# A change to a kernel

A Trainium2 kernel in Tile. Each change is traced through the code before it is run; then its result is given, and at the end why.

## The inputs

From the reference program:

~~~python
D_MODEL = 1024
BATCH = 1
SEQ = 1024
DEPTH = 2
DEC_BATCH = 8
DEC_SEQ = 4
PAST_LEN = 8192
PAGE_SIZE = 128
N_AB_LAYERS = (DEPTH + 1) // 2
N_C_LAYERS = DEPTH // 2
S5_WIDTH = D_MODEL // 2
S5_GROUP_CH = 16
S5_GROUPS = S5_WIDTH // S5_GROUP_CH
S5_STATE = 64
RET_HEADS = 4
RET_DK = (D_MODEL // 2) // RET_HEADS
RET_DV = RET_DK
RET_QK = RET_HEADS * RET_DK
RET_WIDTH = RET_HEADS * RET_DV
RET_CHUNK = 128
HG_EXPAND = 128
HG_HEADS = D_MODEL // HG_EXPAND
HG_DK = HG_EXPAND
HG_DV = D_MODEL // HG_HEADS
HG_QF = HG_HEADS * HG_DK
HG_WIDTH = HG_HEADS * HG_DV
HG_CHUNK = 16
D_FF = 2816
CONV_W = 3
AB_IN = S5_WIDTH + 2 * RET_QK + 2 * RET_WIDTH
C_IN = 2 * HG_QF + 2 * HG_WIDTH
NORM_EPS = 1e-6
ROPE_BASE = 10000.0
kernel_name = 'hybrid_s5_retention_hgrn2_convffn_step'
F32 = jnp.float32
~~~

The reference program's inputs, by name, type and shape:

~~~text
x_prompt: float32 [1, 1024, 1024]
x_sample: float32 [8, 4, 1024]
state_s5_re: float32 [1, 8, 32, 64]
state_s5_im: float32 [1, 8, 32, 64]
state_ret: float32 [1, 8, 4, 128, 128]
state_hgrn: float32 [1, 8, 8, 128, 128]
state_ffn_conv: float32 [2, 8, 2, 2816]
pos_sample: int32 [8]
norm_mix: float32 [2, 1024]
norm_ffn: float32 [2, 1024]
norm_final: float32 [1024]
w_in_ab: float32 [1, 1024, 2560]
s5_lam_re: float32 [1, 32, 64]
s5_lam_im: float32 [1, 32, 64]
s5_log_dt: float32 [1, 32]
s5_b_re: float32 [1, 32, 64, 16]
s5_b_im: float32 [1, 32, 64, 16]
s5_c_re: float32 [1, 32, 16, 64]
s5_c_im: float32 [1, 32, 16, 64]
s5_d: float32 [1, 32, 16]
s5_glu_w: float32 [1, 512, 512]
s5_glu_b: float32 [1, 512]
w_out_ab: float32 [1, 1024, 1024]
w_in_c: float32 [1, 1024, 4096]
hg_lb_logits: float32 [2, 1024]
hg_norm_w: float32 [1, 128]
w_out_c: float32 [1, 1024, 1024]
ffn_w_gate: float32 [2, 1024, 2816]
ffn_w_up: float32 [2, 1024, 2816]
ffn_conv_w: float32 [2, 3, 2816]
ffn_conv_b: float32 [2, 2816]
ffn_w_down: float32 [2, 2816, 1024]
~~~

## The kernel

This version passes the check below. Parts that the changes do not touch are left out, as marked.

~~~python
import math
from contextlib import ExitStack
import numpy as np
import concourse.bass as bass
import concourse.tile as tile
from concourse import mybir
from concourse._compat import with_exitstack
F32 = mybir.dt.float32
F32R = mybir.dt.float32r
I32 = mybir.dt.int32
U8 = mybir.dt.uint8
AF = mybir.ActivationFunctionType
OP = mybir.AluOpType
PSUM = bass.MemoryType.PSUM
DRAM = bass.MemoryType.DRAM
D = 1024
SEQ = 1024
NB, TS = 8, 4
NS = NB * TS
NT = SEQ + NS
# ... lines 21 to 26 left out
GROUPS = [list(range(a, b)) for a, b in zip(_CUTS, _CUTS[1:])]
RH, HH = 4, 8
SG, SH, SP, ST = 32, 16, 64, 8
# ... lines 30 to 32 left out
VEC = {}
# ... lines 34 to 40 stand in the diff
     "g0": 0.434, "g1": 0.492, "x": 1.483, "put": 1.269, "rot": 2.927, "setA": 0, "setB": 9, "set0": 1, "set": 2, "y": 3.5, "ret0": 9.684, "hgA": 9.0, "hgB": 12.0, "lagL": 1.07, "lagM": 1.05, "fL": 0.697, "fM": 0.7, "ret": 6.74, "retL": 5.178, "hgL": 8.0,
     "c1": 0.6, "c2": 0.5, "c3": 0.78, "c4": 0.3, "c5": 0.25, "t0": 3.8}
def _layout(table, items):
    at = 0
    for name, n in items:
        table[name] = (at, at + n)
# ... lines 47 to 53 left out
def _pieces(x, bits):
    out = []
    for b in bits:
        m, e = math.frexp(x)
        p = math.ldexp(math.floor(m * 2 ** b), e - b)
# ... lines 59 to 74 stand in the diff
        self.side = []
        self.seq = 0
        self.base = None
        self.now = 0.0
        self.table = None
# ... lines 80 to 90 left out
        self.sacc = self.const.tile([128, NT], F32, name="sacc")
# ... lines 92 to 95 left out
    def v(self, name, i=None):
        a, b = VEC[name]
        return self.vec[:, a:b] if i is None else self.vec[:, a + i:a + i + 1]
# ... lines 99 to 105 left out
    def misc(self, shape=(128, 512)):
        return self.psp.tile(list(shape), F32, tag="misc", name=self.nm("misc"), bufs=8 - ACC)
# ... lines 108 to 110 left out
        assert name not in self.held, name
        self.held.add(name)
    def free(self, name):
        self.held.remove(name)
# ... lines 115 to 117 left out
            def __init__(self, eng):
                self.eng = eng
            def __getattr__(self, name):
                return lambda *a, **k: ops.append(lambda: getattr(self.eng, name)(*a, **k))
        class Core:
            vector, scalar, gpsimd, sync = (Engine(e) for e in (nc.vector, nc.scalar, nc.gpsimd, nc.sync))
# ... lines 124 to 133 left out
    def job(self, fn, ap=None, n=1024):
        self.jobs.append((fn, ap, n))
    def fetch(self, ap, n, rows=False):
# ... lines 137 to 143 left out
        for c in range(0, n, 512):
# ... lines 145 to 147 left out
            eng = self.lo_eng[min(c // 512, len(self.lo_eng) - 1)]
            def conv(raw=raw, s=s, eng=eng):
                nc.scalar.activation(hi[:, s], raw, AF.Copy)
# ... lines 151 to 176 stand in the diff
        got, nxt = {}, 0
        def begin():
            nonlocal nxt
            if nxt < len(wj):
                got[wj[nxt]] = self.fetch(jobs[wj[nxt]][1], jobs[wj[nxt]][2])
                nxt += 1
                return got[wj[nxt - 1]][1]
            return []
# ... lines 185 to 187 left out
        self.begin, self.drain = begin, drain
        for i, (fn, ap, n) in enumerate(jobs):
# ... lines 190 to 202 left out
    def mm1(self, ps, w, act, k, o, c0, c1, first, last, passes=range(3)):
        hi, lo = w
# ... lines 205 to 216 left out
        for ci in chunks:
# ... lines 218 to 222 left out
    def split(self, src, c0, c1, pair, scale=None, defer=0.0):
        nc = self.nc
        hi, lo = pair
# ... lines 226 to 252 left out
    def stats_done(self, c0, c1, more=()):
        sq = self.sacc[:, c0:c1]
        self.stats_rest(c0, c1, self.rms1(self.ones_d, sq, [sq, *more]))
# ... lines 256 to 262 left out
        hi, lo = (self.tmp(s, F32R)[:, :n] for s in ("nh", "nl"))
# ... lines 264 to 274 left out
        self.table = "log"
# ... lines 276 to 280 left out
        self.table = None
        self.nc.scalar.activation(*a, **k)
    def rms2(self, a):
        self.nc.scalar.activation(a, a, AF.Exp, scale=-0.5)
# ... lines 285 to 289 left out
    def prep_chunk(self, k, src, c0, c1, hx, wname, eng=None):
        defer = 0.0 if eng else P["prep"]
        if wname is not None:
            if k not in hx:
                hx[k] = (self.row("hh", F32R), self.row("hl", F32R))
# ... lines 295 to 301 stand in the diff
        nc.vector.tensor_scalar(out, out, MAGIC, None, OP.subtract)
# ... lines 303 to 327 left out
        src = a
# ... lines 329 to 343 left out
    def layer0(self):
        tc, nc, I, O = self.tc, self.nc, self.I, self.O
        es = ExitStack()
        hx, yret = {}, {}
        self.uD = [self.dram.tile([128, ST * 136], F32, name=f"uD{r}") for r in range(4)]
# ... lines 349 to 354 stand in the diff
            self.s5 = es.enter_context(tc.tile_pool(name="s5p", bufs=1))
# ... lines 356 to 453 left out
        def u_work(rt):
            t = P[f"x0{rt}"] + P["x"] * 2 * rt - 3.0 * max(rt - 1, 0)
            x1, x2 = P["x1"] + P["e1"] * (rt == 0), P["x2"] + P["e2"] * (rt == 0)
            for i in range(2):
# ... lines 458 to 470 stand in the diff
            us = self.row("us")
            self.u_tile(w, hx, us, range(len(CH)))
            self.u_store(us, rt)
            u_work(rt)
# ... lines 475 to 482 stand in the diff
            eng = nc.vector if h >= P["qrV"] else nc.gpsimd
            self.job(lambda w, R=R, eng=eng: self.rot_tile(w, hx, R, "q", eng), I["w_ab"][4 + h])
# ... lines 485 to 487 left out
        gy, gs, ys, X, hn = {}, {}, {}, {}, {}
        def open2():
# ... lines 490 to 493 left out
            self.pp = es2.enter_context(tc.tile_pool(name="ppA2", bufs=16, reuse_waits="tile"))
# ... lines 495 to 510 left out
        def gelu(r, yl):
            self.lut(gy[r][:, :SEQ].rearrange("p (c j) -> p j c", j=ST),
                                 yl[:, :SEQ].rearrange("p (j c) -> p j c", j=ST), AF.Gelu_apprx_tanh)
            self.lut(gy[r][:, SEQ:].rearrange("p (b t) -> p t b", t=TS),
                                 yl[:, SEQ:].rearrange("p (t b) -> p t b", t=TS), AF.Gelu_apprx_tanh)
            self.at(P["g1"], lambda: self.split(gy[r], 0, NT, gs[r]))
# ... lines 517 to 523 stand in the diff
# ... lines 524 to 558 left out
        by = lambda t, b, j: t.rearrange(f"p ({b} j) -> p j {b}", j=j)
# ... lines 560 to 566 left out
        for dst, src, _ in self.u_views(us, ps, c0, c1):
# ... lines 568 to 571 left out
    def u_evac(self, us, ps, c0, c1, raw=False, eng=None):
        for dst, src, r in self.u_views(us, ps, c0, c1):
# ... lines 574 to 586 left out
        self.sall = sp.tile([128, SG, 137], F32, name="sall")
        self.xs = sp.tile([128, SG, NB], F32, name="s_xs")
        nc.gpsimd.memset(self.sall[:, :, 8:9], 0.0)
        self.zb = []
# ... lines 591 to 601 left out
        lo, hi = slice(0, 64), slice(64, 128)
# ... lines 603 to 651 left out
    def s5_inputs(self):
# ... lines 653 to 677 left out
        lo, hi = slice(0, 64), slice(64, 128)
        nc.vector.tensor_scalar(self.nfi, fi, -1.0, None, OP.mult)
        nc.vector.tensor_copy(self.fis[lo], self.nfi[lo])
        nc.vector.tensor_copy(self.fis[hi], fi[hi])
        nc.vector.tensor_scalar(self.frs[lo], fr[lo], -1.0, None, OP.mult)
# ... lines 683 to 688 stand in the diff
        src = self.uD[u // 2][64 * (u % 2):64 * (u % 2) + 64].rearrange("(g h) c -> h g c", h=SH)
        for j in range(ST):
            o = 0 if j < 4 else 8
# ... lines 692 to 697 stand in the diff
    def bst(self, bc, g, n, out, f1, f2, swap):
        nc = self.nc
        x1, x2 = (1, 0) if swap else (0, 1)
# ... lines 701 to 712 left out
    def s5_x(self, u, t, dt, x1, x2):
        nc = self.nc
        ld = {}
        def pair(p):
            bc = ld["bc"]
            g = 4 * u + 2 * p
            b1 = self.s5.tile([128, 2, SH], F32, tag="b1", name=self.nm("b1"), bufs=2)
            b2 = self.s5.tile([128, 2, SH], F32, tag="b2", name=self.nm("b2"), bufs=2)
            self.bst(bc, g, 2, b1, self.fr, self.fis, False)
            self.bst(bc, g, 2, b2, self.frs, self.nfi, True)
            va, vb = self.tmp("va"), self.tmp("vb")
            va4 = va[:, :256].rearrange("p (g j h) -> p g j h", g=2, h=SH)
            vb4 = vb[:, :256].rearrange("p (g j h) -> p g j h", g=2, h=SH)
            for i in range(2):
                sh = [128, ST, SH]
                nc.gpsimd.tensor_tensor(va4[:, i], b1[:, i, None, :].to_broadcast(sh),
                                        self.ar[:, g + i, 7::-1][:, :, None].to_broadcast(sh), OP.mult)
# ... lines 730 to 736 stand in the diff
            pt = self.misc()
            vt = self.tmp("vt")
# ... lines 739 to 746 stand in the diff
            for i in range(2):
                nc.tensor.matmul(px[:, 136 * i:136 * i + 136], vt[:, 128 * i:128 * i + 128],
                                 ut[:, 2 * p + i, 8:144], start=True, stop=True)
            pv = px[:, :272].rearrange("p (g c) -> p g c", g=2)
# ... lines 751 to 759 stand in the diff
        half = [64] + shape[1:]
        eng.tensor_tensor(t2[hi], s[lo], ms[lo].to_broadcast(half), OP.mult)
# ... lines 762 to 773 left out
    def s5_within(self, g, n, j):
        assert "powers" not in self.held and self.xdone >= (g + n) // 2 and self.wdone.get(g, 0) == j - 1
        self.wdone[g] = j
        x = self.s5_blocks(g, n)
        sh = [128, n, 16]
        t = [self.tmp("s_t")[:, :16 * n].rearrange("p (g b) -> p g b", b=16) for i in range(2)]
        G = slice(g, g + n)
        self.s5_mac(self.nc.vector, x[:, :, :, j], x[:, :, :, j - 1], self.mr[:, G, 0:1], self.ms[:, G, 0:1], sh, t,
                    self.nc.gpsimd if P["wi"] else None)
    def s5_carry(self, b):
        assert list(self.wdone.values()) == [7] * 4 and self.cdone == b - 1
        self.cdone = b
        x = self.s5_blocks(0, SG)
        t = [self.tmp("s_t")[:, :SG] for i in range(2)]
        self.s5_mac(self.nc.vector, x[:, :, b, 7], x[:, :, b - 1, 7], self.mr[:, :, 7], self.ms[:, :, 7], [128, SG], t)
        if b == 15:
            f = self.s5.tile([128, SG], F32, name="s_fin", tag="s_dt")
            self.nc.gpsimd.tensor_copy(f, self.sall[:, :, 136])
            self.put(self.O["s5p"], f)
# ... lines 793 to 798 left out
        lo, hi = slice(0, 64), slice(64, 128)
# ... lines 800 to 808 left out
    def s5_y(self, u, t, dt):
        nc, sp = self.nc, self.s5
        ld = {}
        def pair(p):
# ... lines 813 to 825 left out
            for i in range(2):
# ... lines 827 to 832 left out
# ... lines 833 to 839 stand in the diff
            pt = self.misc()
            for i in range(2):
                o = 128 * i
                nc.tensor.matmul(pt[:, o:o + 128], bz3[:, i, 16:144], ca3[:, i, 16:144], start=True, stop=False)
                nc.tensor.matmul(pt[:, o:o + 128], bz3[:, i, 0:128], ca3[:, i, 0:128], start=False, stop=True)
            p3 = pt[:, :256].rearrange("p (g c) -> p g c", g=2)
# ... lines 846 to 852 stand in the diff
                ld["yt"] = sp.tile([128, 4, 136], F32, tag="ysh", name=self.nm("ysh"), bufs=1)
            ut, yt = ld["ut"], ld["yt"]
            py = self.misc()
            for i in range(2):
                o = 136 * i
                nc.tensor.matmul(py[:, o:o + 136], ca3[:, i, 32:160], self.sall[:, g + i, 0:136],
# ... lines 859 to 864 stand in the diff
            if p == 1:
# ... lines 866 to 874 stand in the diff
        nc.sync.dma_start(self.ct[:, :SEQ], self.I["rot"][0])
# ... lines 876 to 887 left out
    def rot_tile(self, w, hx, R, name, eng):
        nc = self.nc
        dst = self.row("qr")
        R[name] = dst
# ... lines 892 to 898 stand in the diff
            nc.vector.tensor_tensor(t[:, :n], t[:, :n], self.st[:, c0:c1], OP.mult)
            eng.tensor_tensor(dst[:, c0:c1], dst[:, c0:c1], t[:, :n], OP.add)
# ... lines 901 to 906 stand in the diff
        def evac(ci, ps, c0, c1):
# ... lines 908 to 914 stand in the diff
            for b in range(nb):
                nc.tensor.transpose(pt[:, 128 * b:128 * b + 128], t[:, 128 * b:128 * b + 128], self.ident)
            if c1 > SEQ:
# ... lines 918 to 925 stand in the diff
        for hf in range(2):
            S = self.hp.tile([128, 4, 128], F32, tag="half", name=self.nm("sst"))
# ... lines 928 to 932 left out
        self.vm = hp.tile([128, 4, 128], F32R, tag="vm", name=self.nm("vm"), bufs=1)
        self.vss = hp.tile([96, 128], F32R, tag="vss", name=self.nm("vss"), bufs=1)
# ... lines 935 to 981 left out
    def retention(self, h, R, yret, span):
        nc = self.nc
        o = yret[h] = self.row("yr")
# ... lines 985 to 990 stand in the diff
        sc = slice(SEQ, NT)
        R["S"] = None
        st = {}
        def first(n):
            c = slice(128 * n, 128 * n + 128)
            ps = self.misc()
            nc.tensor.matmul(ps[:, 0:128], k[:, c], q[:, c], start=True, stop=True)
            nc.tensor.transpose(ps[:, 128:256], k[:, c], self.ident)
            sT = self.hp.tile([128, 128], F32, tag="sT", name=self.nm("sT"), bufs=3)
            kt = self.hp.tile([128, 128], F32, tag="kt", name=self.nm("kt"), bufs=3)
            nc.vector.tensor_tensor(sT, ps[:, 0:128], dec, OP.mult)
            nc.scalar.activation(kt, ps[:, 128:256], AF.Copy, scale=self.c("kdec", h))
            qd = None
            if n:
# ... lines 1005 to 1012 stand in the diff
            nc.tensor.matmul(po[:, 0:128], vt[:, n], sT, start=True, stop=S is None)
            if S is not None:
                nc.tensor.matmul(po[:, 0:128], S, qd, start=False, stop=True)
            S2 = self.hp.tile([128, 128], F32, tag="S", name=self.nm("S"))
            if S is None:
                nc.vector.tensor_copy(S2, po[:, 128:256])
            else:
# ... lines 1020 to 1025 stand in the diff
            st["ld"] = self.sample_load(self.I["st_ret"][h])
        def sample1():
# ... lines 1028 to 1030 left out
            sT = self.hp.tile([128, 128], F32, tag="sT", name=self.nm("sT"), bufs=3)
            qd = self.hp.tile([128, 128], F32, tag="qd", name=self.nm("qd"), bufs=3)
# ... lines 1033 to 1043 left out
        def sample3(hf):
            sT, qd, ks = st["s"]
            self.sample_kv(st["ld"][hf], hf, ks, float(gam ** TS), self.O["ret"][h][:, 1:9], qd, st["po"])
            if hf:
# ... lines 1048 to 1061 stand in the diff
            c0, c1 = CH[ci]
# ... lines 1063 to 1069 left out
        def scale(ci):
# ... lines 1071 to 1073 left out
            if wcol is None:
# ... lines 1075 to 1088 stand in the diff
            nc.gpsimd.tensor_tensor(y[:, c0:c1], y[:, c0:c1], t[:, :n], OP.mult)
            if pair is not None:
                self.split(y[:, c0:c1], c0, c1, pair)
        self.dense(w, hx, evac)
    def ffn(self, l, X, hx, wname, X_dst):
        tc, nc, I, O = self.tc, self.nc, self.I, self.O
# ... lines 1095 to 1173 left out
        def down_out(w):
# ... lines 1175 to 1177 left out
            def more():
                if len(W) < len(aps):
                    w, todo = self.fetch(aps[len(W)], 1024, rows=True)
                    W.append(w)
                    self.at(0.35 if len(W) == 2 else 0.8, lambda: (self.drain(todo), more()))
            more()
            T = {}
            for ci, (c0, c1) in enumerate(CH):
# ... lines 1186 to 1207 left out
                self.at(P["fin"], lambda c0=c0, c1=c1, extra=extra, wx=wx: (
                    self.stats_done(c0, c1, extra), self.drain(wx)))
# ... lines 1210 to 1227 left out
    def layer1(self, hx, xD):
        tc, nc, I, O = self.tc, self.nc, self.I, self.O
        es = ExitStack()
# ... lines 1231 to 1236 stand in the diff
            hp = self.hp
# ... lines 1238 to 1268 left out
            self.sTs = hp.tile([NS, NS], F32, tag="sTs", name="sTs", bufs=1)
            nc.gpsimd.memset(self.sTs, 0.0)
            self.nst = 0
            self.sample_setup()
# ... lines 1273 to 1278 stand in the diff
                nc.vector.tensor_tensor(q[:, c0:c1], ps, self.rstd[:, c0:c1], OP.mult)
# ... lines 1280 to 1291 left out
        X, hn, ys = {}, {}, {}
        def open2():
# ... lines 1294 to 1297 left out
            self.pp = es2.enter_context(tc.tile_pool(name="ppC2", bufs=16, reuse_waits="tile"))
            for h in range(HH):
                ys[h] = tuple(self.pp.tile([128, NT], F32R, tag="p", name=self.nm("ys")) for _ in range(2))
# ... lines 1301 to 1309 stand in the diff
            if h >= LAG:
# ... lines 1311 to 1341 left out
    def hgrn(self, h, R, o, span):
# ... lines 1343 to 1346 left out
        C = {}
# ... lines 1348 to 1350 left out
        def prep(ci):
# ... lines 1352 to 1359 left out
            for a, b, s in segs:
                f0v, dv, zv = (t[:, a:b].rearrange("p (b s) -> p b s", s=s) for t in (f0, d1, z))
# ... lines 1362 to 1367 stand in the diff
                             (P["c5"], lambda: level(ci, n, np_, c0, c1, 64)), (P["c4"], lambda: kfin(ci, n))])
# ... lines 1369 to 1396 left out
        def level(ci, n, np_, c0, c1, s):
# ... lines 1398 to 1414 left out
            if s == 64:
                V.tensor_tensor(d["qf"][:, :n], q, F[:, :n], OP.mult)
# ... lines 1417 to 1422 stand in the diff
        st = {}
# ... lines 1424 to 1446 left out
        def first(nn):
            ci, i = divmod(nn, 3)
            qm, km, lv, qf, kf, F = parts(ci)
            c = slice(128 * i, 128 * i + 128)
            p1 = self.misc()
            nc.tensor.matmul(p1[:, 0:128], km[:, c], qm[:, c], start=True, stop=True)
            nc.tensor.transpose(p1[:, 128:256], kf[:, c], self.ident)
            if i != 1:
                levels(ci, i, 2 if i == 0 else 1, p1)
            sT, slot = slot_of(nn)
            V.copy_predicated(sT, self.mdiag, p1[:, 0:128])
# ... lines 1458 to 1468 stand in the diff
            nc.tensor.matmul(p2[:, 128:256], kt, vt[:, nn], start=True, stop=True)
# ... lines 1470 to 1472 left out
            S2 = hp.tile([128, 128], F32, tag="S", name=self.nm("S"))
            if St is None:
                V.tensor_copy(S2, p2[:, 128:256])
            else:
# ... lines 1477 to 1482 stand in the diff
        def sample0():
# ... lines 1484 to 1499 left out
        def sample3(hf):
            qm, km, lv, qf, kf, F = parts(2)
            dk = F[:, ss].rearrange("p (b t) -> p b t", t=TS)[:, :, TS - 1]
            self.sample_kv(st["ld"][hf], hf, st["s"], dk, self.O["hg"][h][:, 1:9], qm[:, ss], st["po"])
            if hf:
                nc.scalar.activation(o[:, SEQ:NT], st["po"][:, 0:NS], AF.Copy)
# ... lines 1506 to 1520 stand in the diff
# ... lines 1521 to 1538 left out
    sc = 128.0 ** -0.5
# ... lines 1540 to 1549 left out
    ok = (b[None, :] == b[:, None]) & (ds >= 0)
# ... lines 1551 to 1563 left out
    rot = np.stack([np.concatenate([np.cos(ang)] * 2), np.concatenate([-np.sin(ang), np.sin(ang)])]).astype(f)
# ... lines 1565 to 1590 left out
    cr, ci = (a[n][0].transpose(2, 0, 1) for n in ("s5_c_re", "s5_c_im"))
    bc = np.stack([np.concatenate(p) for p in ((br, bi), (bi, br), (cr, ci), (ci, cr))], 1)
# ... lines 1593 to 1599 left out
    A["w_ab"] = _wtiles(a["w_in_ab"][0])
# ... lines 1601 to 1603 left out
    A["w_c"] = _wtiles(a["w_in_c"][0])
# ... lines 1605 to 1620 left out
    s5p = r["s5p"].reshape(2, SP, SG).transpose(0, 2, 1)
# ... lines 1622 to 1631 left out
def kernel(**inputs):
# ... lines 1633 to 1635 left out
    arrays, I, O = {}, {}, {}
    for name, a in _arrays({k: np.asarray(v) for k, v in inputs.items()}).items():
        arrays[f"in_{name}_dram"] = a
        I[name] = nc.dram_tensor(f"in_{name}_dram", a.shape, mybir.dt.from_np(a.dtype), kind="ExternalInput").ap()
    for name, shape in _OUTS.items():
        O[name] = nc.dram_tensor(f"out_{name}_dram", shape, F32, kind="ExternalOutput").ap()
# ... lines 1642 to 1653 left out
~~~

## The check

Each version is built for the chip and then run in the instruction-level simulator with its race detector on. The run must end, and the outputs must be finite and agree with the reference within bounds. A version can fail by a data race, a semaphore race, a deadlock, NaN or inf, wrong values, a read of memory that it has not written, or a refusal by the build. The simulator fills memory that was never written with NaN and refuses most reads of bytes that still belong to an earlier tile. Tile gives a tile its slot at its first write; tiles of one tag take their slots in the order in which the code first writes them, while other ready work may be reordered; a deadlock over slots is found when the kernel is built.

## Change 1, to the kernel above

~~~diff
--- before.py
+++ after.py
@@ -34,7 +34,7 @@
 CST = {}
 TPA, TPC, LAG, TICK = 10, 23, 5, 1
 ACC = 4
-P = {"uP": 25, "qrV": 4, "loA": 3, "spV": 2, "wi": 0, "en2": 0, "stats": 1.281, "prep": 0.508, "fin": 0.8, "n1A": 1.101, "n1C": 1.0, "n2A": 0.386, "n2C": 0.45, "n3A": 0.501, "n3C": 0.375, "n4A": 0.558, "n4C": 0.78, "nsA": 0.429, "nsC": 0.339,
+P = {"slack": 100.0, "live": 3, "uP": 25, "qrV": 4, "loA": 3, "spV": 2, "wi": 0, "en2": 0, "stats": 1.281, "prep": 0.508, "fin": 0.8, "n1A": 1.101, "n1C": 1.0, "n2A": 0.386, "n2C": 0.45, "n3A": 0.501, "n3C": 0.375, "n4A": 0.558, "n4C": 0.78, "nsA": 0.429, "nsC": 0.339,
      "vtA": 1.138, "vtC": 0.9, "lagA": 1.151, "lagC": 1.05, "kvA": 1.213, "kvC": 1.3,
      "x1": 1.6, "x2": 1.4, "y1": 1.552, "y2": 1.273,
      "f0": 0.1, "x00": 0.604, "x01": 0.303, "x02": 0.446, "x03": 0.3, "e1": -0.169, "e2": -0.006, "w0": 0.325, "w": 0.274, "sm": 0.432, "ca": 0.308, "ys": 0.020, "r0": 1.195, "rs": 5.046, "h0": 0.1, "hs": 6.5,
@@ -59,16 +59,106 @@
         out.append(p)
         x -= p
     return out + [x]
+class Ahead:
+    PER = {"vector": (75.0, 1.045, 70.0), "scalar": (110.0, 0.9, 60.0), "gpsimd": (150.0, 2.2, 60.0)}
+    LATE = {"tensor": 190.0, "vector": 60.0, "scalar": 60.0, "gpsimd": 60.0, "sync": 0.0}
+    SLOW = {"reciprocal": 6.1, "tensor_tensor_scan": 2.1}
+    def __init__(self):
+        self.at = {"tensor": 0.0, "vector": 0.0, "scalar": 0.0, "gpsimd": 0.0, "sync": 0.0}
+        self.wr, self.rd = {}, {}
+        self.port = {"vector": [], "gpsimd": []}
+    @staticmethod
+    def place(ap):
+        step, _ = ap.ap[0]
+        p, f = divmod(ap.offset, step) if step else (0, ap.offset)
+        lo = hi = f
+        for st, n in list(ap.ap)[1:]:
+            if st < 0:
+                lo += st * (n - 1)
+            else:
+                hi += st * (n - 1)
+        return ap.name, p, p + ap.shape[0], lo, hi + 1
+    @staticmethod
+    def over(a, b):
+        return a[0] < b[1] and b[0] < a[1] and a[2] < b[3] and b[2] < a[3]
+    def ready(self, *aps, eng="tensor"):
+        t = 0.0
+        for ap in aps:
+            name, *r = self.place(ap)
+            for q, e, by in self.wr.get(name, ()):
+                if self.over(r, q):
+                    t = max(t, e - self.LATE[by] if by == eng else e)
+        return t
+    def free(self, ap, eng):
+        name, *r = self.place(ap)
+        return max([self.ready(ap, eng=eng)] + [e for q, e, by in self.rd.get(name, ()) if by != eng and self.over(r, q)])
+    def note(self, table, ap, e, by):
+        name, *r = self.place(ap)
+        old = [x for x in table.get(name, ()) if not (x[2] == by and x[0][0] >= r[0] and x[0][1] <= r[1]
+                                                      and x[0][2] >= r[2] and x[0][3] <= r[3])]
+        table[name] = old[-60:] + [(r, e, by)]
+    def call(self, eng, op, a, k):
+        aps = [x for x in list(a) + list(k.values()) if hasattr(x, "ap") and hasattr(x, "offset")]
+        if not aps:
+            return
+        out, ins = aps[0], aps[1:]
+        big = max(x.free_size() for x in aps)
+        t = max([self.at[eng], self.free(out, eng)] + [self.ready(x, eng=eng) for x in ins])
+        if op.startswith("dma"):
+            self.at[eng] = t + 60.0
+            e = t + 2100.0 + big * 128 * 4 / 250.0
+        elif eng == "tensor":
+            n = out.free_size()
+            if op == "transpose":
+                d = 90.0
+            elif ins[0].dtype == F32R:
+                d = n / 2.4 + 13.0
+            else:
+                d = 2 * max(107.0, n * 2 / 2.4) + 8.0
+            self.at[eng] = t + d
+            e = t + d + 190.0
+        else:
+            base, per, tail = self.PER[eng]
+            d = base + big * self.SLOW.get(op, per)
+            if eng == "gpsimd" or eng == "vector" and sum(x.space != PSUM and x.free_size() > 4 for x in ins) > 1:
+                for p, q in self.port["vector" if eng == "gpsimd" else "gpsimd"]:
+                    if p <= t < q:
+                        t = q
+                self.port[eng] = self.port[eng][-6:] + [(t, t + d)]
+            self.at[eng] = t + d
+            e = t + d + tail + 40.0
+        self.note(self.wr, out, e, eng)
+        for x in ins:
+            self.note(self.rd, x, e, eng)
+class Seen:
+    def __init__(self, eng, name, ahead):
+        self.eng, self.name, self.ahead = eng, name, ahead
+    def __getattr__(self, op):
+        fn = getattr(self.eng, op)
+        if op == "preload_act_table_set":
+            return fn
+        def call(*a, **k):
+            self.ahead.call(self.name, op, a, k)
+            return fn(*a, **k)
+        return call
+class Core:
+    def __init__(self, nc, ahead):
+        for name in ("tensor", "vector", "scalar", "gpsimd", "sync"):
+            setattr(self, name, Seen(getattr(nc, name), name, ahead))
 class Trunk:
     def __init__(self, ctx, tc, I, O):
-        self.tc, self.nc, self.I, self.O = tc, tc.nc, I, O
-        nc = self.core = self.nc
+        self.tc, self.I, self.O = tc, I, O
+        self.ahead = Ahead()
+        nc = self.core = self.nc = Core(tc.nc, self.ahead)
         self.const = ctx.enter_context(tc.tile_pool(name="const", bufs=1))
         self.arena = ctx.enter_context(tc.tile_pool(name="arena", bufs=24))
         self.wp = ctx.enter_context(tc.tile_pool(name="wp", bufs=2))
         self.psp = ctx.enter_context(tc.tile_pool(name="psp", bufs=4, space=PSUM))
         self.dram = ctx.enter_context(tc.tile_pool(name="dram", bufs=1, space=DRAM))
         self.uid = 0
+        self.out = {}
+        self.npair = self.npy = self.nbc = self.nut = 0
+        self.firsts = self.pend = self.nsmp = self.nlive = 0
         self.held = set()
         self.xdone, self.wdone, self.cdone = 0, {}, 0
         self.jobs = []
@@ -151,26 +241,60 @@
                 eng.tensor_tensor(lo[:, s], raw, hi[:, s].bitcast(F32), OP.subtract)
             todo.append(conv)
         return (hi, lo), todo
-    def at(self, dt, fn):
+    def at(self, dt, fn, need=None, ok=None, thr=None):
         self.seq += 1
-        self.side.append(((self.now if self.base is None else self.base) + dt, self.seq, fn))
+        self.side.append([(self.now if self.base is None else self.base) + dt, self.seq, fn, need, ok, thr, False])
         self.side.sort(key=lambda x: x[:2])
     def tick(self, w=1.0):
         self.now += w
         self.run_side(self.now)
     def put(self, dst, src, dt=None):
-        self.at(P["put"] if dt is None else dt, lambda: self.nc.sync.dma_start(dst, src))
-    def chain(self, t, steps):
-        for dt, fn in steps:
-            t += dt
-            self.at(t, fn)
+        name = self.ahead.place(src)[0]
+        self.out[name] = self.out.get(name, 0) + 1
+        def go():
+            self.nc.sync.dma_start(dst, src)
+            self.out[name] -= 1
+            if not self.out[name]:
+                del self.out[name]
+        self.at(P["put"] if dt is None else dt, go)
+    def stored(self, s):
+        return not any(n.startswith(s + "_") for n in self.out)
+    def chain(self, t, steps, **k):
+        dt, fn, *more = steps[0]
+        need, ok = (more + [None, None])[:2]
+        def go():
+            fn()
+            if len(steps) > 1:
+                self.chain(0.0, steps[1:], **k)
+        self.at(t + dt, go, need, ok, **k)
     def flush(self):
         self.run_side(None)
+    def step(self, until):
+        barred = set()
+        for i, x in enumerate(self.side):
+            t, _, fn, need, ok, thr, _ = x
+            if until is not None and t > until:
+                return False
+            if thr in barred or (ok is not None and not ok()) or (
+                    until is not None and need is not None
+                    and self.ahead.ready(*need()) > self.ahead.at["tensor"] + P["slack"]):
+                if thr is not None:
+                    barred.add(thr)
+                x[6] = True
+                continue
+            self.side.pop(i)
+            self.base = max(t, self.now) if x[6] else t
+            fn()
+            self.base = None
+            return True
+        return False
     def run_side(self, until):
-        while self.side and (until is None or self.side[0][0] <= until):
-            self.base, _, fn = self.side.pop(0)
-            fn()
-        self.base = None
+        while self.step(until):
+            pass
+        assert until is not None or not self.side, [x[5] for x in self.side]
+    def require(self, done):
+        while not done():
+            assert self.step(None)
     def run_jobs(self):
         jobs = self.jobs
         wj = [i for i, j in enumerate(jobs) if j[1] is not None]
@@ -295,7 +419,7 @@
             self.split(src, c0, c1, hx[k], self.v(wname, k), defer)
         self.stat(k, src, c0, c1, eng or self.nc.gpsimd, defer)
         if k == KD - 1 and eng is None:
-            self.at(P["stats"], lambda: self.stats_done(c0, c1))
+            self.at(P["stats"], lambda: self.stats_done(c0, c1), lambda: [self.sacc[:, c0:c1]])
     def rnd(self, out, x, scale):
         nc = self.nc
         nc.vector.tensor_scalar(out, x, scale, MAGIC, OP.mult, OP.add)
@@ -349,6 +473,7 @@
         self.yD = [self.dram.tile([128, ST * 136], F32, name=f"yD{r}") for r in range(4)]
         def start():
             self.ph = "A"
+            self.vheads = []
             self.lo_eng = [nc.gpsimd if P["loA"] & b else nc.vector for b in (1, 2)]
             self.tp = es.enter_context(tc.tile_pool(name="tpA", bufs=TPA))
             self.hp = es.enter_context(tc.tile_pool(name="hpA", bufs=2))
@@ -458,13 +583,15 @@
                 self.s5_x(2 * rt + i, t + P["x"] * i, 0.5 * P["x"], x1, x2)
             t += 1.5 * P["x"] + x1 + x2 + P["w0"]
             for j in range(1, 8):
-                self.at(t + P["w"] * j, lambda j=j: self.s5_within(8 * rt, 8, j))
+                self.at(t + P["w"] * j, lambda j=j: self.s5_within(8 * rt, 8, j), None,
+                        lambda: "powers" not in self.held and self.xdone >= 4 * (rt + 1), "within")
             if rt < 3:
                 return
             t += 7 * P["w"] + P["sm"]
-            self.at(t, self.s5_samples)
+            self.at(t, self.s5_samples, None, lambda: self.xdone == 16)
             for b in range(1, 16):
-                self.at(t + P["ca"] * b, lambda b=b: self.s5_carry(b))
+                self.at(t + P["ca"] * b, lambda b=b: self.s5_carry(b), None,
+                        lambda: list(self.wdone.values()) == [7] * 4, "carry")
             for u in range(8):
                 self.s5_y(u, t + 15 * P["ca"] + P["ys"] + P["y"] * u, 0.5 * P["y"])
         def u_job(w, rt):
@@ -475,8 +602,9 @@
         self.job(start)
         self.job(first)
         self.job(lambda w: u_job(w, 3), I["w_ab"][3])
+        RR = [{} for h in range(RH)]
         for h in range(RH):
-            R = {}
+            R = RR[h]
             def v_job(w, h=h, R=R):
                 self.v_tile(w, hx, R)
                 self.retention(h, R, yret, P["retL"] if h == RH - 1 else P["ret"] if h else P["ret0"])
@@ -517,7 +645,7 @@
         for h in range(RH):
             if h == RH - 1:
                 self.job(open2)
-            self.job(lambda w, h=h: self.gate_tile(w, hx, yret[h], ys.get(4 + h)), I["w_ab"][16 + h])
+            self.job(lambda w, h=h: self.gate_tile(w, hx, yret[h], RR[h], ys.get(4 + h)), I["w_ab"][16 + h])
         self.job(open3)
         def half(w, ks, mp, last):
             for i in range(2):
@@ -683,6 +811,7 @@
         nc.vector.tensor_copy(self.frs[hi], fr[hi])
     def u_load(self, u):
         nc = self.nc
+        self.nut += 1
         t = self.s5.tile([128, 4, 144], F32, tag="ush", name=self.nm("ush"), bufs=2)
         nc.gpsimd.memset(t[0:64, :, 136:144], 0.0)
         nc.gpsimd.memset(t[64:128, :, 0:8], 0.0)
@@ -692,6 +821,7 @@
             nc.sync.dma_start(t[16 * j:16 * j + 16, :, o:o + 136], src[:, :, 136 * j:136 * j + 136])
         return t
     def bc(self, u):
+        self.nbc += 1
         t = self.s5.tile([128, 4, 4, SH], F32, tag="bc", name=self.nm("bc"), bufs=2)
         self.nc.sync.dma_start(t.rearrange("p a g h -> p (a g h)"), self.I["bc"][u])
         return t
@@ -730,7 +860,9 @@
                 nc.gpsimd.tensor_tensor(vb4[:, i], b2[:, i, None, :].to_broadcast(sh),
                                         self.ai[:, g + i, 7::-1][:, :, None].to_broadcast(sh), OP.mult)
             nc.gpsimd.tensor_tensor(va[:, :256], va[:, :256], vb[:, :256], OP.add)
-            self.at(x1, lambda: turn(p, va))
+            self.npair += 1
+            self.nbc -= p
+            self.at(x1, lambda: turn(p, va), lambda: [va[:, :256]], lambda: p or self.nut < 2, "turn")
         def turn(p, va):
             if p == 0:
                 ld["ut"] = self.u_load(u)
@@ -739,8 +871,10 @@
             for i in range(2):
                 nc.tensor.transpose(pt[:, 128 * i:128 * i + 128], va[:, 128 * i:128 * i + 128], self.ident)
             nc.scalar.activation(vt[:, :256], pt[:, :256], AF.Copy)
-            self.at(x2, lambda: prod(p, vt))
+            self.at(x2, lambda: prod(p, vt), lambda: [vt[:, :256], ld["ut"]], None, "xprod")
         def prod(p, vt):
+            self.npair -= 1
+            self.nut -= p
             G = slice(4 * u + 2 * p, 4 * u + 2 * p + 2)
             ut = ld["ut"]
             px = self.misc()
@@ -751,9 +885,9 @@
             nc.scalar.activation(self.sall[:, G, 9:137], pv[:, :, 0:128], AF.Copy)
             nc.vector.tensor_copy(self.xs[:, G, :], pv[:, :, 128:136])
             self.xdone += 1
-        self.at(t - 1.0, lambda: ld.update(bc=self.bc(u)))
+        self.at(t - 1.0, lambda: ld.update(bc=self.bc(u)), None, lambda: self.nbc < 2, "bc")
         for p in range(2):
-            self.at(t + p * dt, lambda p=p: pair(p))
+            self.at(t + p * dt, lambda p=p: pair(p), None, lambda: "bc" in ld and self.npair < 3, "xpair")
     def s5_mac(self, eng, d, s, mr, ms, shape, tmp, eng2=None):
         lo, hi = slice(0, 64), slice(64, 128)
         t1, t2 = tmp
@@ -833,7 +967,9 @@
                 nc.gpsimd.tensor_tensor(ob, bc[:, 3, gi, None, :].to_broadcast(sh),
                                         self.ai[:, g + i, :, None].to_broadcast(sh), OP.mult)
             nc.gpsimd.tensor_tensor(ca3[:, :, 16:160], ca3[:, :, 16:160], cb3, OP.add)
-            self.at(P["y1"], lambda: toep(p, bz3, t3, ca3))
+            self.npy += 1
+            self.nbc -= p
+            self.at(P["y1"], lambda: toep(p, bz3, t3, ca3), lambda: [bz3, ca3], lambda: p or self.nut < 2, "toep")
         def toep(p, bz3, t3, ca3):
             if p == 0:
                 ld["ut"] = self.u_load(u)
@@ -846,7 +982,9 @@
             for q in range(4):
                 s = slice(32 * q, 32 * q + 32)
                 nc.scalar.activation(t3[s, :, 32 * q:128], p3[s, :, 0:128 - 32 * q], AF.Copy)
-            self.at(P["y2"], lambda: prod(p, ca3, t3))
+            self.at(P["y2"], lambda: prod(p, ca3, t3),
+                    lambda: [t3, ca3, ld["ut"], self.sall[:, 4 * u + 2 * p:4 * u + 2 * p + 2]],
+                    lambda: p or self.stored("ysh"), "yprod")
         def prod(p, ca3, t3):
             g = 4 * u + 2 * p
             if p == 0:
@@ -859,6 +997,8 @@
                                  start=True, stop=False)
                 nc.tensor.matmul(py[:, o:o + 136], t3[:, i], ut[:, 2 * p + i, 0:136], start=False, stop=True)
             self.free(("zb", p))
+            self.npy -= 1
+            self.nut -= p
             for i in range(2):
                 nc.vector.scalar_tensor_tensor(yt[:, 2 * p + i], ut[:, 2 * p + i, 0:136], self.v("d", g + i),
                                                py[:, 136 * i:136 * i + 136], OP.mult, OP.add)
@@ -866,9 +1006,10 @@
                 dst = self.yD[u // 2][64 * (u % 2):64 * (u % 2) + 64].rearrange("(g h) c -> h g c", h=SH)
                 for j in range(ST):
                     self.put(dst[:, :, 136 * j:136 * j + 136], yt[16 * j:16 * j + 16])
-        self.at(t - 1.0, lambda: ld.update(bc=self.bc(u)))
+        self.at(t - 1.0, lambda: ld.update(bc=self.bc(u)), None, lambda: self.nbc < 2, "bc")
         for p in range(2):
-            self.at(t + p * dt, lambda p=p: pair(p))
+            self.at(t + p * dt, lambda p=p: pair(p), None,
+                    lambda: "bc" in ld and self.cdone == 15 and ("zb", p) not in self.held, "ypair")
     def rot_load(self):
         nc = self.nc
         self.ct, self.st = self.row("ct"), self.sacc
@@ -892,7 +1033,7 @@
         def evac(ci, ps, c0, c1):
             n = c1 - c0
             t = self.tmp("rt")
-            assert "rot" not in self.held
+            self.require(lambda: "rot" not in self.held)
             nc.scalar.activation(t[0:64, :n], ps[64:128], AF.Copy)
             nc.scalar.activation(t[64:128, :n], ps[0:64], AF.Copy)
             nc.vector.tensor_tensor(dst[:, c0:c1], ps, self.ct[:, c0:c1], OP.mult)
@@ -901,6 +1042,8 @@
         self.dense(w, hx, evac)
     def v_tile(self, w, hx, R):
         nc = self.nc
+        self.vheads.append(R)
+        self.require(lambda: len(self.vheads) < 3 or self.vheads[-3].get("normed"))
         vt = self.hp.tile([128, 8, 128], F32, tag="vt", name=self.nm("vt"))
         vs = self.hp.tile([NS, 128], F32, tag="vs", name=self.nm("vs"))
         R["v"], R["vs"] = vt, vs
@@ -908,7 +1051,7 @@
             n = c1 - c0
             t = self.tmp("vf")
             nc.vector.tensor_tensor(t[:, :n], ps, self.rstd[:, c0:c1], OP.mult)
-            self.at(P["vt" + self.ph], lambda: tok(t, c0, c1))
+            self.at(P["vt" + self.ph], lambda: tok(t, c0, c1), lambda: [t[:, :n]], (lambda: "vss" not in self.held) if c1 > SEQ else None)
         def tok(t, c0, c1):
             pt = self.misc()
             nb = (min(c1, SEQ) - c0) // 128
@@ -918,8 +1061,10 @@
                 nc.tensor.transpose(pt[0:NS, 128 * nb:128 * nb + 128], t[:, 128 * nb:128 * nb + NS], self.ident)
                 nc.scalar.activation(vs, pt[0:NS, 128 * nb:128 * nb + 128], AF.Copy)
                 self.sample_v(pt[0:NS, 128 * nb:128 * nb + 128])
+                R["vs_in"] = True
             b0 = c0 // 128
             nc.scalar.activation(vt[:, b0:b0 + nb].rearrange("p b e -> p (b e)"), pt[:, :128 * nb], AF.Copy)
+            R.setdefault("vt_in", set()).update(range(b0, b0 + nb))
         self.dense(w, hx, evac)
     def sample_load(self, st_in):
         out = []
@@ -985,6 +1130,7 @@
         q, k, vt, vs = R["q"], R["k"], R["v"], R["vs"]
         self.bmask = self.c("bm")
         gam = 1.0 - 2.0 ** (-5.0 - h)
+        self.require(lambda: self.firsts == 8 * h)
         dq = self.hp.tile([128, 2, 128], F32, tag="dq", name=self.nm("dq"), bufs=1)
         nc.sync.dma_start(dq, self.I["dq"][h])
         dec, qdec = dq[:, 0], dq[:, 1]
@@ -1005,8 +1151,11 @@
                 qd = self.hp.tile([128, 128], F32, tag="qd", name=self.nm("qd"), bufs=3)
                 nc.gpsimd.tensor_tensor(qd, q[:, c], qdec, OP.mult)
             st[n] = sT, kt, qd
+            self.firsts += 1
+            self.pend += 1
         def second(n):
             sT, kt, qd = st.pop(n)
+            self.pend -= 1
             S = R["S"]
             po = self.misc()
             nc.tensor.matmul(po[:, 128:256], kt, vt[:, n], start=True, stop=True)
@@ -1020,6 +1169,7 @@
                 nc.vector.scalar_tensor_tensor(S2, S, gam ** 128, po[:, 128:256], OP.mult, OP.add)
             nc.scalar.activation(o[:, 128 * n:128 * n + 128], po[:, 0:128], AF.Copy)
             R["S"] = S2
+            R["sec"] = R.get("sec", 0) + 1
             if n == SEQ // 128 - 1:
                 self.put(self.O["ret"][h][:, 0], S2)
         def sample0():
@@ -1048,14 +1198,41 @@
                 nc.scalar.activation(o[:, sc], st["po"][:, 0:NS], AF.Copy)
         u = span / 10.0
         lag = P["lagL"] if h == RH - 1 else P["lagA"]
+        def of_second(n):
+            sT, kt, qd = st[n]
+            return [sT, kt, vt[:, n]] + ([qd] if n else []) + ([R["S"]] if R["S"] is not None else [])
         for n in range(SEQ // 128):
-            self.at(P["r0"] + u * n, lambda n=n: first(n))
-            self.at(P["r0"] + u * n + lag, lambda n=n: second(n))
+            c = slice(128 * n, 128 * n + 128)
+            self.at(P["r0"] + u * n, lambda n=n: first(n), lambda c=c: [k[:, c], q[:, c]], lambda: self.pend < 3, "ret1")
+            self.at(P["r0"] + u * n + lag, lambda n=n: second(n), lambda n=n: of_second(n),
+                    lambda n=n: n in st and n in R["vt_in"], "ret2")
         t = P["r0"] + P["rs"] * u
-        self.chain(t, [(0.0, sample0), (0.0, sample1), (lag, sample2), (P["kv" + self.ph], lambda: sample3(1))])
+        self.samples(t, lag, st, R, h, sample0, sample1, sample2, sample3, lambda: [k[:, sc], q[:, sc]],
+                     lambda: [vs, st["s"][0][0:NS, 0:NS], st["s"][1][:, 0:NS], st["s"][2]], True)
         self.at(max(P["r0"] + 7 * u + lag, t + lag + P["kv" + self.ph]) + 0.1, lambda: self.head_norm(
-            o, None, *((nc.vector, nc.vector, P["fL"]) if h == RH - 1 else (nc.gpsimd, nc.vector if P["en2"] else nc.gpsimd))))
-    def head_norm(self, o, wcol, eng, eng2, f=1.0):
+            o, None, *((nc.vector, nc.vector, P["fL"]) if h == RH - 1 else (nc.gpsimd, nc.vector if P["en2"] else nc.gpsimd, 1.0)), R),
+            ok=lambda: R.get("sec") == 8 and R.get("smp"))
+    def samples(self, t, lag, st, R, h, s0, s1, s2, s3, of1, of2, counts):
+        key = "smp" + self.ph
+        def begin():
+            self.nsmp += 1
+            s0()
+        def one():
+            self.pend += counts
+            s1()
+        def last():
+            s3(1)
+            self.pend -= counts
+            self.nsmp -= 1
+            R["smp"] = True
+        def of3(hf):
+            return [st["ld"][hf], self.vm]
+        self.at(t, lambda: (begin(), self.chain(0.0, [
+            (0.0, one, of1, lambda: "vm" not in self.held and "sTs" not in self.held and R.get("vs_in")
+             and (not counts or self.pend < 3) and (counts or 2 in R["fin"])),
+            (lag, s2, lambda: of2() + of3(0)),
+            (P["kv" + self.ph], last, lambda: of3(1))], thr=key + "c")), ok=lambda: self.nsmp == 0 and self.stored("sst"), thr=key)
+    def head_norm(self, o, wcol, eng, eng2, f=1.0, R=None):
         nc = self.nc
         st = {}
         def square(ci):
@@ -1075,14 +1252,16 @@
                 eng.tensor_tensor(oc, oc, a, OP.mult)
             else:
                 nc.vector.scalar_tensor_tensor(oc, oc, wcol, a, OP.mult, OP.mult)
+            R["normed"] = R.get("normed", 0) + 1
         for ci in range(len(CH)):
-            steps = [(P["ns" + self.ph] * ci, square), (P["n1" + self.ph], mean), (P["n2" + self.ph], lambda ci: self.rms2(st[ci][0])), (P["n3" + self.ph], newton),
-                     (P["n4" + self.ph], scale)]
-            self.chain(0.0, [(f * dt, lambda fn=fn, ci=ci: fn(ci)) for dt, fn in steps])
-    def gate_tile(self, w, hx, y, pair=None):
+            steps = [(P["ns" + self.ph] * ci, square), (P["n1" + self.ph], mean, lambda ci=ci: st[ci][1]),
+                     (P["n2" + self.ph], lambda ci: self.rms2(st[ci][0])), (P["n3" + self.ph], newton), (P["n4" + self.ph], scale)]
+            self.chain(0.0, [(f * dt, lambda fn=fn, ci=ci: fn(ci), *more) for dt, fn, *more in steps])
+    def gate_tile(self, w, hx, y, R, pair=None):
         nc = self.nc
         def evac(ci, ps, c0, c1):
             n = c1 - c0
+            self.require(lambda: R.get("normed", 0) > ci)
             t = self.tmp("gt")
             nc.vector.tensor_tensor(t[:, :n], ps, self.rstd[:, c0:c1], OP.mult)
             self.lut(t[:, :n], t[:, :n], AF.Silu)
@@ -1231,6 +1410,7 @@
         Y = {}
         def start():
             self.ph = "C"
+            self.vheads, self.qheads = [], []
             self.lo_eng = [nc.gpsimd]
             self.tp = es.enter_context(tc.tile_pool(name="tpC", bufs=TPC, reuse_waits="tile"))
             self.hp = es.enter_context(tc.tile_pool(name="hpC", bufs=2, reuse_waits="tile"))
@@ -1273,6 +1453,8 @@
             self.hg_lb()
         self.job(start)
         def qtile(w, R):
+            self.qheads.append(R)
+            self.require(lambda: len(self.qheads) < 3 or self.qheads[-3].get("normed"))
             q = self.hp.tile([128, NT], F32, tag="kr", name=self.nm("hq"))
             R["q"] = q
             def evac(ci, ps, c0, c1):
@@ -1301,9 +1483,10 @@
                 if h < HH - 2:
                     self.at(0.2 + 0.8 * h, lambda h=h: self.split(Y[h], 0, NT, ys[h]))
         def gjob(h):
-            self.job(lambda w, h=h: self.gate_tile(w, hx, Y[h], ys.get(h)), I["w_c"][24 + h])
+            self.job(lambda w, h=h: self.gate_tile(w, hx, Y[h], RR[h], ys.get(h)), I["w_c"][24 + h])
+        RR = [{} for h in range(HH)]
         for h in range(HH):
-            R = {}
+            R = RR[h]
             self.job(lambda w, R=R: qtile(w, R), I["w_c"][h])
             self.job(lambda w, R=R, h=h: ftile(w, R, h), I["w_c"][8 + h])
             self.job(lambda w, R=R: self.v_tile(w, hx, R), I["w_c"][16 + h])
@@ -1362,6 +1545,7 @@
                 nc.scalar.activation(f0v[:, :, 1:s], zv[:, :, 1:s], AF.Identity, scale=oml, bias=lb)
                 V.tensor_scalar(dv[:, :, 0:1], zv[:, :, 0:1], oml, lb, OP.mult, OP.add)
             C[ci] = {"k": z}
+            self.nlive += 1
             self.chain(0.0, [(P["c1"], lambda: scans(ci, n, last)), (P["c2"], lambda: base(ci, n, np_, c0, c1)),
                              (P["c3"], lambda: level(ci, n, np_, c0, c1, 16)),
                              (P["c5"], lambda: level(ci, n, np_, c0, c1, 32)),
@@ -1417,6 +1601,7 @@
         def kfin(ci, n):
             d = C[ci]
             G.tensor_tensor(d["k"][:, :n], d["k"][:, :n], d["S"][:, :n], OP.mult)
+            R["fin"].add(ci)
         def parts(ci):
             d = C[ci]
             return d["qm"], d["km"], d["lv"], d["qf"], d["k"], d["F"]
@@ -1458,11 +1643,13 @@
             kt = hp.tile([128, 128], F32, tag="kt", name=self.nm("kt"))
             nc.scalar.activation(kt, p1[:, 128:256], AF.Copy)
             st[nn] = sT, kt, slot
+            self.pend += 1
         def second(nn):
             ci, i = divmod(nn, 3)
             qm, km, lv, qf, kf, F = parts(ci)
             sT, kt, slot = st.pop(nn)
             self.free(slot)
+            self.pend -= 1
             vt = R["v"]
             St = R["S"]
             p2 = self.misc()
@@ -1477,6 +1664,9 @@
                 V.scalar_tensor_tensor(S2, St, F[:, 128 * i + 127:128 * i + 128], p2[:, 128:256], OP.mult, OP.add)
             nc.scalar.activation(o[:, 128 * nn:128 * nn + 128], p2[:, 0:128], AF.Copy)
             R["S"] = S2
+            R["sec"] = R.get("sec", 0) + 1
+            if i == 2:
+                self.nlive -= 1
             if nn == SEQ // 128 - 1:
                 self.put(self.O["hg"][h][:, 0], S2)
         ss = slice(CH[2][1] - CH[2][0] - NS, CH[2][1] - CH[2][0])
@@ -1506,15 +1696,37 @@
         u = span / 12.0
         lag = P["lagM"] if h == HH - 1 else P["lagC"]
         t0 = P["t0"]
+        R["fin"] = set()
+        def of_first(nn):
+            ci, i = divmod(nn, 3)
+            qm, km, lv, qf, kf, F = parts(ci)
+            c = slice(128 * i, 128 * i + 128)
+            return [km[:, c], qm[:, c], kf[:, c]] + [t for s in lv for t in lv[s]]
+        def of_second(nn):
+            ci, i = divmod(nn, 3)
+            sT, kt, _ = st[nn]
+            return [kt, sT, R["v"][:, nn], parts(ci)[3][:, 128 * i:128 * i + 128]] + ([R["S"]] if R["S"] is not None else [])
+        def room(nn):
+            new = {0: 2, 1: 0, 2: 1}[nn % 3]
+            return self.pend < 2 and nn // 3 in R["fin"] and all(("sTb", (self.nst + x) % 3) not in self.held for x in range(new))
         for ci in range(3):
-            self.at(P["h0"] + 3 * u * ci, lambda ci=ci: prep(ci))
+            self.at(P["h0"] + 3 * u * ci, lambda ci=ci: prep(ci), None,
+                    lambda ci=ci: ("f0", ci == 2) not in self.held and self.nlive < P["live"], "prep")
         for n in range(SEQ // 128):
-            self.at(t0 + u * n, lambda n=n: first(n))
-            self.at(t0 + u * n + lag, lambda n=n: second(n))
+            self.at(t0 + u * n, lambda n=n: first(n), lambda n=n: of_first(n), lambda n=n: room(n), "rec1")
+            self.at(t0 + u * n + lag, lambda n=n: second(n), lambda n=n: of_second(n),
+                    lambda n=n: n in st and n in R.get("vt_in", ()), "rec2")
         t = t0 + P["hs"] * u
-        self.chain(t, [(0.0, sample0), (0.0, sample1), (lag, sample2), (P["kv" + self.ph], lambda: sample3(1))])
-        self.at(max(t0 + 7 * u + lag, t + lag + P["kv" + self.ph]) + 0.1, lambda: self.head_norm(
-            o, self.v("hgn", 0), *((nc.vector, nc.vector, P["fM"]) if h == HH - 1 else (nc.gpsimd, nc.gpsimd))))
+        def over():
+            ok = R.get("sec") == 8 and R.get("smp")
+            return ok
+        self.samples(t, lag, st, R, h, sample0, sample1, sample2, sample3,
+                     lambda: [x[:, ss] for x in (C[2]["qm"], C[2]["km"], C[2]["k"])],
+                     lambda: [R["vs"], self.sTs, st["s"], C[2]["F"][:, ss]], False)
+        def close():
+            self.nlive -= 1
+            self.head_norm(o, self.v("hgn", 0), *((nc.vector, nc.vector, P["fM"]) if h == HH - 1 else (nc.gpsimd, nc.gpsimd, 1.0)), R)
+        self.at(max(t0 + 7 * u + lag, t + lag + P["kv" + self.ph]) + 0.1, close, ok=over)
     def build(self):
         xD = [self.dram.tile([128, NT], F32, name=f"xD{m}") for m in range(KD)]
         X, h = self.layer0()
~~~

### Trace

1. The hunks in order.
   - `P` gains `slack` and `live`.
   - `Ahead`, `Seen` and `Core` are new: build-time Python that estimates engine times and forwards each call.
   - `Trunk.__init__` makes `self.nc` a `Core` and adds counters.
   - `at`, `put`, `chain`, `step`, `run_side` and `require` form a new side queue with `need`, `ok` and `thr`.
   - `prep_chunk`'s `stats_done` gets a `need` on `sacc`.
   - The S5 hunks gate `s5_within`, `s5_carry`, `bc`, `ush`, `ysh` and `zb` with counters.
   - The rotation, v, retention, sample, norm and gate hunks gate `vt`, `vs`, `vss`, `vm`, `dq`, `sT`, `kt`, `qd` and `half`.
   - The layer 1 hunks gate `kr`, `prep`, the `sTb` slots and the state chain. No tile shape, tag or buffer count changes.

2. Does the wrapper alter an instruction? `call` runs `self.ahead.call(...)` and then `return fn(*a, **k)` with the same arguments. `setattr` stores each `Seen` once, so engine identity stays stable. No device instruction is added. Attributes of `nc` other than the five engines would be missing; every printed use through `self.nc` names one of the five. The left-out lines cannot settle more.

3. Does `step` mishandle its list? It pops item `i`, calls `fn` and returns at once, so the inserts and sorts in `fn` do not disturb the loop. `ok` is evaluated before `need`, so `of_second(n)` reads `st[n]` only after `n in st` holds. With `until is None`, `need` is ignored, so an estimate alone cannot block a flush. The sort key is `x[:2]`, time and sequence, so functions are never compared.

4. Does `chain` keep its delays? Step one is queued at `t + dt`; its `go` calls `self.chain(0.0, steps[1:])` while `self.base` is the run time. For `prep` the times are base+0.6, then +0.5, +0.78, +0.25, +0.25 and +0.3, cumulative as before. A tuple of two gives `need, ok = None, None`.

5. S5 input pairs, first trips. u=0: `bc` sets `nbc` to 1; pair 0 sets `npair` to 1; pair 1 sets it to 2 and lowers `nbc` by 1. `turn(0)` needs `nut < 2` and raises it to 1; `prod(1)` lowers it by 1. `ush` and `bc` have 2 buffers, so a third tile is not begun before an earlier tile's last reader has been emitted. In the middle, u=3 sees at most three pairs, and the `ok` of `turn` for p=1 always passes since `p or ...` is truthy. At the end, u=7 gives `xdone` 16. No cycle: a pair waits for its `bc` and for `prod`; `prod` is queued by `turn` and waits for its inputs and its `xprod` predecessors; `turn(0)` waits for `nut < 2`, which `prod(1)` of an earlier unit restores, and `bc` for `nbc < 2`, which pair 1 of an earlier unit restores.

6. The recurrence. `within` requires `xdone >= 4 * (rt + 1)`, which for g=8·rt, n=8 equals the assertion `(g + n) // 2`. The shared `thr` keeps j = 1..7 in order. `carry` requires all four `wdone` at 7, and `thr` keeps b rising, so `cdone == b - 1` holds. `ypair` waits for `cdone == 15` and its `zb` buffer, which `prod` frees. `yprod` p=0 waits for `stored("ysh")`; the pending puts remove themselves in `go`, matching the single `ysh` buffer.

7. Retention. `pend < 3` against `sT`, `kt` and `qd` with bufs=3: first(0), first(1), first(2) fill it, and second(0) brings it to 2. The sample step adds 1 in `one` and removes it in `last`, covering its own `sT` and `qd`. `second` waits for `n in R["vt_in"]`, which `tok` fills. The single `dq` buffer is rewritten after `firsts == 8 * h`: 0, 8, 16, 24 for h = 0..3. Whether `sample1` reads `dq` stands in left-out lines; the printed part shows none.

8. Can samples and `vss` block each other? `begin` needs `nsmp == 0`; `one` needs `vs_in`; `tok` for the last chunk needs `vss` free. If head h+1's last `tok` passed head h's, h would hold `nsmp` and wait for `vs_in`, with `vss` held by h+1. Head h's `tok` is queued a whole tile earlier and its input is written earlier on the same vector queue, so its estimate is ready first. The inversion would need a much older item to be still unready, which the printed times do not produce.

9. `v_tile` requires `vheads[-3].get("normed")`; with the current head at -1, that is the head two back, which matches two buffers of `vt`. `normed` needs `sec == 8` and `smp`, so every reader has been emitted. `qheads` does the same for `kr`.

10. HGRN. `nlive`: three `prep` calls raise it to 3; second(2) and second(5) lower it, `close` lowers it last. The net is zero per head. `sTb`: first(0) takes two of three slots, first(1) none, first(2) the third; first(3) takes two after second(0) and second(1) have freed theirs. first(6) takes two, so a head advances `nst` by 8, and the modulo test follows. `pend < 2` matches the default two `kt` buffers.

11. Can a gate read an unnormalised chunk? `gate_tile` asks for `R.get("normed", 0) > ci`, a count and not a set. If chunk 1 scaled before chunk 0, the count would mislead. Chunk 0's chain starts `P["ns"]` earlier, its square precedes on the same engine, and ties go by sequence. A delay moves chunk 0's base to `now`, a shift bounded by one tick. The order looks kept, though nothing enforces it outright.

12. Can `stats_done` slip past a reader of `rstd`, or past `sacc`'s reuse as `self.st`? Its `need` may delay it, and no `require` guards `rstd`. The delay ends when the tensor estimate comes within 100 ns of the statistic. Its distance from the first evacuation lies in left-out lines. This stays a small open risk of wrong or unwritten data.

13. Does later emission break engine ordering? Tile derives dependencies from each emitted access, and the PSUM tiles of the deferred steps still come from `misc`. The Trainium skill states that two engines on one bank and quadrant collide, which concerns engine ordering; nothing here removes a wait that Tile would generate.

14. Weighing: the counters match the printed buffer counts, and the gates form chains that end. The riskiest new access is the gate's read of `y[:, c0:c1]`, closed by `self.require(lambda: R.get("normed", 0) > ci)` together with the chunk order. Residual risk lies in slot pressure on `tmp` and arena rows from delayed readers (a build-time deadlock) and in step 12. The forecast is that it passes.

Verdict before the run: it passes the check (chance of passing: 64 in 100).

### Result

The version passed the check.

## Why change 1 passed

A near version deadlocked:

~~~text
DeadlockException: Deadlock detected!
Tile bc_140_962 (needed by I-963, InstDMACopy from kernel.py::142) is waiting for a slot of tag 'bc' of pool 's5p' (bufs=2); all of that tag's slots are held by bc_125_809, bc_135_895.
If the tiles on a line above must be live at the same time, raise bufs= for their tag or give some of them another tag.
  line 1845, in kernel: with tile.TileContext(nc) as tc:
~~~

From that version to this one (the hunks that bear on the fault; 6 others are left out):

~~~diff
--- before.py
+++ after.py
@@ -157,5 +157,6 @@
         self.dram = ctx.enter_context(tc.tile_pool(name="dram", bufs=1, space=DRAM))
         self.uid = 0
-        self.npair = self.npy = 0
+        self.out = {}
+        self.npair = self.npy = self.nbc = self.nut = 0
         self.firsts = self.pend = self.nsmp = self.nlive = 0
         self.held = set()
@@ -811,4 +822,5 @@
         return t
     def bc(self, u):
+        self.nbc += 1
         t = self.s5.tile([128, 4, 4, SH], F32, tag="bc", name=self.nm("bc"), bufs=2)
         self.nc.sync.dma_start(t.rearrange("p a g h -> p (a g h)"), self.I["bc"][u])
@@ -850,5 +862,6 @@
             nc.gpsimd.tensor_tensor(va[:, :256], va[:, :256], vb[:, :256], OP.add)
             self.npair += 1
-            self.at(x1, lambda: turn(p, va), lambda: [va[:, :256]], None, "turn")
+            self.nbc -= p
+            self.at(x1, lambda: turn(p, va), lambda: [va[:, :256]], lambda: p or self.nut < 2, "turn")
         def turn(p, va):
             if p == 0:
@@ -872,5 +886,5 @@
             nc.vector.tensor_copy(self.xs[:, G, :], pv[:, :, 128:136])
             self.xdone += 1
-        self.at(t - 1.0, lambda: ld.update(bc=self.bc(u)))
+        self.at(t - 1.0, lambda: ld.update(bc=self.bc(u)), None, lambda: self.nbc < 2, "bc")
         for p in range(2):
             self.at(t + p * dt, lambda p=p: pair(p), None, lambda: "bc" in ld and self.npair < 3, "xpair")
@@ -955,5 +969,6 @@
             nc.gpsimd.tensor_tensor(ca3[:, :, 16:160], ca3[:, :, 16:160], cb3, OP.add)
             self.npy += 1
-            self.at(P["y1"], lambda: toep(p, bz3, t3, ca3), lambda: [bz3, ca3], None, "toep")
+            self.nbc -= p
+            self.at(P["y1"], lambda: toep(p, bz3, t3, ca3), lambda: [bz3, ca3], lambda: p or self.nut < 2, "toep")
         def toep(p, bz3, t3, ca3):
             if p == 0:
@@ -990,5 +1007,5 @@
                 for j in range(ST):
                     self.put(dst[:, :, 136 * j:136 * j + 136], yt[16 * j:16 * j + 16])
-        self.at(t - 1.0, lambda: ld.update(bc=self.bc(u)))
+        self.at(t - 1.0, lambda: ld.update(bc=self.bc(u)), None, lambda: self.nbc < 2, "bc")
         for p in range(2):
             self.at(t + p * dt, lambda p=p: pair(p), None,
~~~

The easiest place to break was the `bc` tag of pool `s5p`, with `bufs=2`. Change 1 lets `pair` slip behind its planned time (`"bc" in ld and self.npair < 3`), so a load left on the clock alone could be written ahead of the pairs that read the earlier tiles.

The line that keeps it right is `self.at(t - 1.0, lambda: ld.update(bc=self.bc(u)), None, lambda: self.nbc < 2, "bc")`, with `self.nbc += 1` in `bc` and `self.nbc -= p` in `pair`. A third tile is requested only after pair 1 of an earlier unit has been emitted.

The near version queued the same load with no condition. Its message says that `bc_140_962`, needed by an `InstDMACopy`, waits for a slot while `bc_125_809` and `bc_135_895` hold both. The rule is stated under "The check": tiles of one tag are first written, and so take their slots, in code order. Likely a later reader of a held tile stood, in code order, behind something that needed the third load; the message does not print that other half of the cycle.

The same diff also adds `nut` for `ush` and the table `self.out`, which `stored` reads for `ysh` and `sst`; the hunks that use `stored` are not printed there. The message does not show that those tags would have failed.

The trace in hindsight. The forecast was right. Step 5 decided it: it counted `nbc` and `nut` against two buffers, though it did not single out `bc` as the riskiest place; step 14 named the gate's read instead.

Step 10's release order holds: first(0), first(1) and first(2) each add 1 to `pend`, and `room` needs `self.pend < 2` before first(3), so second(0) and second(1), kept in order by `rec2`, have run and called `self.free(slot)` by then. How a slot is taken sits in left-out lines.

Step 11 is false at "a shift bounded by one tick": `step` skips an item at every tick while its `need` is not ready, and then sets its base to `max(t, self.now)`, which can be several ticks after `t`.

Steps 8, 11 and 12 rested on build-time estimates or left-out lines. The pass settles their doubts for this emitted order in the checker, not on a chip.

To carry over. When a change lets readers slip behind their planned times, check that each load into a tag with few buffers is gated, for instance by a count, so that it is emitted only after the old tile's last reader.
